# A change to a kernel

A Trainium2 kernel in Tile. Each change is traced through the code before it is run; then its result is given, and at the end why.

## The inputs

From the reference program:

~~~python
D_MODEL = 1024
BATCH = 1
SEQ = 1024
DEPTH = 2
MIX_WIDTH = D_MODEL
PLE_DIM = 256
QBLOCK = 128
EPS = 1e-6
W_A = MIX_WIDTH // 4
POOL_WINDOWS = (2, 4, 8, 16)
N_POOL_GROUPS = 4
POOL_GC = W_A // N_POOL_GROUPS
W_B = MIX_WIDTH - W_A
DV_B = 128
H_B = W_B // DV_B
DK_B = DV_B // 2
B_ROT = DK_B // 4
ROPE_THETA = 500000.0
W_C = MIX_WIDTH // 2
DV_C = 128
H_C = W_C // DV_C
D_NOPE = 128
D_ROPE = 64
DQK_C = D_NOPE + D_ROPE
Q_LORA = 256
KV_LORA = 128
MLA_THETA = 10000.0
W_D = MIX_WIDTH - W_C
DK_D = 128
DV_D = 128
H_D = W_D // DV_D
CONV_K = 4
CHUNK = 64
CONV_CH = H_D * (2 * DK_D + DV_D)
EVEN_WIDTHS = (W_A, W_A, 2 * H_B * DK_B, 2 * H_B * DK_B, H_B * DV_B, W_B)
ODD_WIDTHS = (Q_LORA, KV_LORA, D_ROPE, W_C, CONV_CH, H_D, H_D, W_D)
kernel_name = "hybrid_pool_diffattn_mla_gdn_trunk"
~~~

The reference program's inputs, by name, type and shape:

~~~text
x: float32 [1, 1024, 1024]
p: float32 [2, 1, 1024, 256]
positions: int32 [1, 1024]
norm_g: float32 [2, 1024]
ple_w_gate: float32 [2, 1024, 1024]
ple_w_proj: float32 [2, 256, 1024]
ev_w_in: float32 [1, 1024, 3584]
ev_pool_w: float32 [1, 4, 64, 64]
ev_pool_scale: float32 [1, 256]
ev_q_norm: float32 [1, 64]
ev_k_norm: float32 [1, 64]
ev_lambda: float32 [1, 4, 64]
ev_subln: float32 [1, 128]
ev_w_out: float32 [1, 1024, 1024]
od_w_in: float32 [1, 1024, 3016]
od_q_a_norm: float32 [1, 256]
od_w_uq: float32 [1, 256, 768]
od_kv_a_norm: float32 [1, 128]
od_w_ukv: float32 [1, 128, 1024]
od_q_norm: float32 [1, 192]
od_k_norm: float32 [1, 192]
od_conv_w: float32 [1, 4, 1536]
od_a_log: float32 [1, 4]
od_dt_bias: float32 [1, 4]
od_o_norm: float32 [1, 128]
od_w_out: float32 [1, 1024, 1024]
~~~

## The kernel

This version passes the check below. Parts that the changes do not touch are left out, as marked.

~~~python
import math
from contextlib import ExitStack
import numpy as np
import concourse.bass as bass
import concourse.tile as tile
from concourse import mybir
from concourse._compat import with_exitstack
F32 = mybir.dt.float32
F32R = mybir.dt.float32r
I32 = mybir.dt.int32
AF = mybir.ActivationFunctionType
ALU = mybir.AluOpType
AX = mybir.AxisListType
PSUM = bass.MemoryType.PSUM
DRAM = bass.MemoryType.DRAM
EPS = 1e-6
NEG = -1e30
P = 128
T_ = 1024
D = 1024
NT = T_ // P
KC = D // P
C_ID, C_MASK, C_ONE, C_LE, C_GT, C_INVF, C_ICNT, C_IW = 0, 128, 640, 768, 896, 1024, 1064, 1096
C_END = 1098
LAM_INIT = 0.8 - 0.6 * math.exp(0.0)
BANKS = dict(acc=2, s=2, tr=1, o=1, x=2)
WINDOWS = (2, 4, 8, 16)
ROOT = (8.0 / 3) ** 4
# ... lines 29 to 37 left out
    f32 = np.power(np.float32(10000.0), -np.arange(32, dtype=np.float32) * np.float32(2.0 / 64))
    c[:, C_INVF:C_INVF + 40] = np.concatenate([f8, f32])[None, :]
    for b in range(2):
        for p in range(P):
            w = WINDOWS[2 * b + p // 64]
            c[p, C_ICNT + 16 * b:C_ICNT + 16 * b + 16] = 1.0 / np.minimum(np.arange(16) + 1, w)
            c[p, C_IW + b] = 1.0 / w
    return c
@with_exitstack
def trunk_kernel(ctx, tc, a, out, layers=2):
    nc = tc.nc
    v, s, g, pe, dma = nc.vector, nc.scalar, nc.gpsimd, nc.tensor, nc.sync
    cp = ctx.enter_context(tc.tile_pool(name="const", bufs=1))
    wp = ctx.enter_context(tc.tile_pool(name="weights", bufs=9))
    pp = ctx.enter_context(tc.tile_pool(name="psum", bufs=2, space=PSUM))
    dp = ctx.enter_context(tc.tile_pool(name="scratch", bufs=1, space=DRAM))
    uid = [0]
    pools = {}
    def nm(p):
        uid[0] += 1
        return f"{p}{uid[0]}"
    def open_pool(name, side="left"):
        st = ExitStack()
        p = st.enter_context(tc.tile_pool(name=name, bufs=1, side=side, reuse_waits="tile"))
        return st, p
    def T(tag, bufs, shape=(512,), dt=F32, pool=None, parts=P):
        return (pool or pools["y"]).tile([parts, *shape], dt, tag=tag, bufs=bufs, name=nm(tag))
    def S(tag, n, bufs=4):
        return pools["sm"].tile([P, n], F32, tag="s_" + tag, bufs=bufs, name=nm(tag))
    def bank(tag):
        return pp.tile([P, 512], F32, tag=tag, bufs=BANKS[tag], name=nm(tag))
    def xt():
        return T("x", 32, dt=F32R, pool=pools["x"])
    cst = cp.tile([P, C_END], F32, name="cst")
    ident = cst[:, C_ID:C_ID + P]
    ones = cst[:, C_ONE:C_ONE + P]
    LE, GT = cst[:, C_LE:C_LE + P], cst[:, C_GT:C_GT + P]
    def vec(pool, name, ap, n):
        t = pool.tile([P, n], F32, name=name)
        dma.dma_start(t, ap)
        return t
    def row(pool, name, ap, n):
        t = pool.tile([P, n], F32, name=name)
        dma.dma_start(t, ap.partition_broadcast(P))
        return t
    def rsqrt(x, n, tag):
        y, t = S(tag + "y", n), S("newton", 16, 2)[:, 0:n]
        v.tensor_scalar(y.bitcast(I32), x.bitcast(I32), -0.5, 1597463007.0, ALU.mult, ALU.add)
        for c in (1.0, 9.0 / 64):
            v.tensor_tensor(out=t, in0=y, in1=y, op=ALU.mult)
            v.scalar_tensor_tensor(out=t, in0=t, scalar=c, in1=x, op0=ALU.mult, op1=ALU.mult)
            v.scalar_tensor_tensor(out=t, in0=t, scalar=-10.0 / 3, in1=t, op0=ALU.add, op1=ALU.mult)
            v.scalar_tensor_tensor(out=y, in0=t, scalar=5.0, in1=y, op0=ALU.add, op1=ALU.mult)
        return y
    def mean_rsqrt(ss, n, width, tag):
        m = S(tag + "m", n, 2)
        v.tensor_scalar(m, ss, ROOT / width, ROOT * EPS, ALU.mult, ALU.add)
        return rsqrt(m, n, tag)
    def copy(i, out_, in_):
        if i % 2 == 0:
            s.copy(out_, in_)
        else:
            v.tensor_copy(out_, in_)
    def split(hi, lo, src, scale=None):
        if scale is None:
            s.copy(hi, src)
            v.tensor_tensor(out=lo, in0=src, in1=hi.bitcast(F32), op=ALU.subtract)
        else:
            s.activation(hi, src, AF.Identity, scale=scale)
            v.scalar_tensor_tensor(out=lo, in0=src, scalar=scale, in1=hi.bitcast(F32),
                                   op0=ALU.mult, op1=ALU.subtract)
    def mm3(ps, lh, ll, rh, rl, first, last):
        pe.matmul(ps, lh, rh, start=first, stop=False)
        pe.matmul(ps, lh, rl, start=False, stop=False)
        pe.matmul(ps, ll, rh, start=False, stop=last)
    def stage(src):
        raw = wp.tile([P, 512], F32, tag="raw", bufs=4, name=nm("raw"))
        dma.dma_start(raw, src)
        return raw
    def wload(ap, c0, n, nk=KC, row=0):
        res = []
        for k in range(row, row + nk):
            raw = wp.tile([P, 512], F32, tag="raw", bufs=4, name=nm("raw"))[:, :n]
            hi = wp.tile([P, 512], F32R, tag="hi", name=nm("wh"))[:, :n]
            lo = wp.tile([P, 512], F32R, tag="lo", name=nm("wl"))[:, :n]
            dma.dma_start(raw, ap[k * P:(k + 1) * P, c0:c0 + n])
            split(hi, lo, raw)
            res.append((hi, lo))
        return res
    def proj_tok(act, w, t, n, ps):
        h, c = divmod(t, 4)
        sl = slice(c * P, c * P + P)
        for k in range(len(w)):
            xh, xl = act[k][h]
            mm3(ps[:, :n], xh[:, sl], xl[:, sl], w[k][0][:, :n], w[k][1][:, :n], k == 0, k == len(w) - 1)
    def proj_T(act, w, j, h, ps, order=None):
        sl = slice(j * P, j * P + P)
        ks = order or list(range(len(w)))
        for i, k in enumerate(ks):
            xh, xl = act[k][h]
            mm3(ps, w[k][0][:, sl], w[k][1][:, sl], xh, xl, i == 0, i == len(ks) - 1)
    def token_rstd(sums):
        ps = bank("o")
        for c in range(4):
            pe.matmul(ps[:, c:c + 1], sums[:, c * P:(c + 1) * P], ones[:, 0:1], start=True, stop=True)
        return mean_rsqrt(ps[:, 0:4], 4, D, "tok")
    def token_row(dst, cols, dg):
        v.tensor_tensor(out=dg.rearrange("p (c d) -> p c d", c=4), in0=ident.unsqueeze(1).to_broadcast([P, 4, P]),
                        in1=cols.unsqueeze(2).to_broadcast([P, 4, P]), op=ALU.mult)
        ps = bank("o")
        pe.matmul(ps, ones, dg, start=True, stop=True)
        s.copy(dst, ps)
    def rope_tables(pool, lo, n, tmp, tab=None):
        ct, st = [(tab or pool.tile)([P, NT, 2 * n], F32, name=nm(i)) for i in ("cos", "sin")]
        acc = st.rearrange("p t n -> p (t n)")[:, 0:NT * n]
        fr = ct.rearrange("p t n -> p (t n)")[:, 0:NT * n]
        ang, part, ti = tmp(F32), tmp(F32), tmp(I32)
# ... lines 155 to 178 left out
        for half in range(2):
# ... lines 180 to 182 left out
        return ct, st
    def rope(eng, x, tmp, ct, st, groups, n):
        nt = x.shape[1]
        def tb(t, lo, hi):
            return t[:, :, lo:hi].unsqueeze(2).to_broadcast([P, nt, groups, hi - lo])
        eng.tensor_tensor(out=tmp[:, :, :, 0:n], in0=x[:, :, :, n:2 * n], in1=tb(st, 0, n), op=ALU.mult)
        eng.tensor_tensor(out=tmp[:, :, :, n:2 * n], in0=x[:, :, :, 0:n], in1=tb(st, n, 2 * n), op=ALU.mult)
        eng.tensor_tensor(out=x, in0=x, in1=tb(ct, 0, 2 * n), op=ALU.mult)
        eng.tensor_tensor(out=x, in0=x, in1=tmp, op=ALU.add)
    def softmax_rows(mms, w, scale, m):
# ... lines 193 to 206 left out
        return pm, sums
    def attend(pm, nblk, vals, ps, banks=("tr",)):
        def product(c, pt):
            for blk in range(4 * c, min(4 * c + 4, nblk)):
                pe.matmul(ps, pt[:, (blk % 4) * P:(blk % 4 + 1) * P], vals(blk), start=blk == 0, stop=blk == nblk - 1)
        last = None
# ... lines 213 to 223 left out
    def scratch(n):
        return [[dp.tile([P, 512], F32, name=f"{n}_{k}_{h}") for h in range(2)] for k in range(KC)]
    cat = [scratch("cat0"), scratch("cat1")]
    ple = [scratch("ple0"), scratch("ple1")]
    res1 = scratch("res1")
    rstd = [cp.tile([P, NT], F32, name=f"rstd{i}") for i in range(2)]
    hrstd = [cp.tile([P, NT], F32, name=f"hrstd{i}") for i in range(2)]
    def set_rstd(layer, h, r):
        v.tensor_copy(rstd[layer][:, 4 * h:4 * h + 4], r)
        v.tensor_scalar(hrstd[layer][:, 4 * h:4 * h + 4], r, 0.5, None, ALU.mult)
# ... lines 234 to 236 left out
    PW, PBUFS = [T_ + 16], {0: 2, 1: 1}
# ... lines 238 to 243 left out
    npos = cp.tile([P, 48], F32, name="npos")
    ps = bank("tr")
# ... lines 246 to 252 left out
    def load_x(h, k, sums):
        raw = slots[h][k]
        dma.dma_start(raw, a["xT"][k * P:(k + 1) * P, h * 512:(h + 1) * 512])
        hi, lo = xt(), xt()
        split(hi, lo, raw, ng[:, k:k + 1])
        hn[k][h] = (hi, lo)
        if k == 0:
            s.activation(sums, raw, AF.Square)
        else:
            sq = T("z", 2)
            s.activation(sq, raw, AF.Square)
            v.tensor_tensor(out=sums, in0=sums, in1=sq, op=ALU.add)
    def finish_x(h, sums):
        set_rstd(0, h, token_rstd(sums))
        token_row(rrow[h], rstd[0][:, 4 * h:4 * h + 4], T("sq", 3))
    L = T_ + 16
# ... lines 269 to 271 left out
    def pool_in(ps, j, h):
        if j < 2:
            v.tensor_tensor(out=px[j][:, 16 + 512 * h:528 + 512 * h], in0=ps, in1=rrow[h], op=ALU.mult)
            return
        ag, th = pg[2 * (j - 2) + h], T("z", 2)
        v.tensor_tensor(out=ag, in0=ps, in1=rrow[h], op=ALU.mult)
        s.activation(th, ag, AF.Tanh, scale=0.5)
        v.scalar_tensor_tensor(out=ag, in0=th, scalar=1.0, in1=ag, op0=ALU.add, op1=ALU.mult)
# ... lines 280 to 309 left out
    neglam = yp.tile([P, 1], F32, name="neglam")
# ... lines 311 to 317 left out
    grow = yp.tile([P, 2, 16], F32, name="grow")
    gcol = yp.tile([P, 2], F32, name="gcol")
    v.memset(gcol, 1.0)
    cosq, sinq = [[yp.tile([P, NT, 16], F32, name=nm(n)) for _ in range(2)] for n in ("cosq", "sinq")]
    for j, n in enumerate(("ev_q_norm", "ev_k_norm")):
        dma.dma_start(grow[:, j, :], a[n].rearrange("o d -> (o d)")[0:16].partition_broadcast(P))
        for lo in (0, 64):
# ... lines 325 to 334 left out
    pw = yp.tile([P, 2, P], F32, name="pw")
# ... lines 336 to 341 left out
        def shift_add(dst, src, sh, lo):
            g.tensor_tensor(out=dst[lo:P, sh:L], in0=src[lo:P, sh:L], in1=src[lo:P, 0:L - sh], op=ALU.add)
            g.memset(dst[lo:P, 0:sh], 0.0)
# ... lines 345 to 361 left out
    def even_proj(hd, st):
# ... lines 363 to 394 left out
        def transposes(h):
            Q, K = T("Q", 3, (4, 512), F32R), T("K", 4, (2, 512), F32R)
# ... lines 397 to 418 left out
        transposes(0)
        yield
        products(3)
        norms(1)
        yield
        transposes(1)
        yield
    def even_attn(hd, st):
        o, ss, fac, prob = [None] * 2, [None] * 2, {}, {}
        def scores(i):
            h, c = divmod(i, 4)
            if c == 0:
                o[h], ss[h] = T("o", 2), S("oss", 4)
            w = (i + 1) * P
            qs = slice(c * P, c * P + P)
            pr = []
            for m in range(2):
                def mms(cc, n, ps, m=m):
                    q, k = st["Q"][h], st["K"][cc]
                    pe.matmul(ps[:, 0:n], q[:, m, qs], k[:, m, 0:n], start=True, stop=False)
                    pe.matmul(ps[:, 0:n], q[:, 2 + m, qs], k[:, m, 0:n], start=False, stop=True)
                pr.append(softmax_rows(mms, w, 0.125, m))
            (p0, s0), (p1, s1) = pr
            r0, r1, cc = S("r0", 1), S("r1", 1), S("cc", 1)
            v.reciprocal(r1, s1)
            v.reciprocal(r0, s0)
            v.tensor_scalar(cc, r1, s0, neglam, ALU.mult, ALU.mult)
            v.scalar_tensor_tensor(out=p0[:, 0:w], in0=p1[:, 0:w], scalar=cc, in1=p0[:, 0:w], op0=ALU.mult, op1=ALU.add)
            fac[i], prob[i] = r0, p0
        def values(i):
            h, c = divmod(i, 4)
            qs = slice(c * P, c * P + P)
            po = bank("o")[:, 0:P]
            attend(prob[i], i + 1, lambda blk: st["V"][blk // 4][:, (blk % 4) * P:(blk % 4 + 1) * P], po, ("tr", "x"))
            s.activation(o[h][:, qs], po, AF.Identity, scale=fac[i])
            s.activation(T("th", 2, (P,)), o[h][:, qs], AF.Square, accum_out=ss[h][:, c:c + 1])
            if c < 3:
                return
            r = mean_rsqrt(ss[h], 4, 128, "on")
            v.tensor_tensor(out=r, in0=r, in1=hrstd[0][:, 4 * h:4 * h + 4], op=ALU.mult)
            for c in range(4):
                qs = slice(c * P, c * P + P)
                v.scalar_tensor_tensor(out=o[h][:, qs], in0=o[h][:, qs], scalar=r[:, c:c + 1], in1=st["G"][h][:, qs],
                                       op0=ALU.mult, op1=ALU.mult)
        def finish(h):
            tr = bank("tr")
            for c in range(4):
                qs = slice(c * P, c * P + P)
                pe.transpose(tr[:, qs], o[h][:, qs], ident)
            ct = T("sq", 3)
            s.activation(ct, tr, AF.Identity, scale=subln)
            dma.dma_start(cat[0][2 + hd][h], ct)
        for i in range(NT):
            scores(i)
            if i:
                values(i - 1)
            if i == 6:
                finish(0)
            yield
        values(NT - 1)
        yield
        finish(1)
        yield
    def ple_proj(layer, slot, outs):
        pT = [[None, None] for _ in range(2)]
        for h in range(2):
            for k in range(2):
                hi, lo = slot(), slot()
                split(hi, lo, stage(a["pT"][layer, k * P:(k + 1) * P, h * 512:(h + 1) * 512]))
                pT[k][h] = (hi, lo)
        yield
        for gq in range(2):
            w = wload(a["ple_w_proj"][layer], 512 * gq, 512, nk=2)
            for j in range(4):
                for h in range(2):
                    ps, t = bank("acc"), outs()
                    proj_T(pT, w, j, h, ps)
                    copy(h * (1 - layer), t, ps)
                    dma.dma_start(ple[layer][4 * gq + j][h], t)
                yield
    def fresh():
        return dict(Q=[], K=[], V=[], G=[])
    def step(*gens):
        for it in gens:
            next(it, None)
    st = fresh()
    ahead = even_proj(0, st)
    step(ahead)
    even_pool(0)
    step(ahead)
    even_pool(1)
    step(ahead, ahead)
    done = iter(())
    for hd in range(6):
# ... lines 513 to 516 left out
        else:
            ahead = ple_proj(0, xt, lambda: T("z", 2, (2, 512))[:, 0])
        step(at, at, ahead, late, done, at, at, ahead, at, at, ahead, at, ahead, at, at)
        done = at
    step(done)
    step(*[ahead] * 32)
    ystack.close()
    def out_stage(layer, w_out, res, nxt, beside=None):
        stk, pools["y"] = open_pool(f"out{layer}")
        pools["sm"] = pools["y"] if layer == 0 else gp
        ca = [[None, None] for _ in range(KC)]
        order = [0, 1, 2, 3, 4, 5, 6, 7] if layer == 0 else [4, 5, 6, 7, 0, 1, 2, 3]
        def load_cat(h):
            for k in order:
                hi, lo = xt(), xt()
                split(hi, lo, stage(cat[layer][k][h]))
                ca[k][h] = (hi, lo)
        load_cat(0)
        hp = [[None, None] for _ in range(KC)]
        for gq in range(2):
            w = wload(w_out, 512 * gq, 512)
            for h in range(2):
                if gq == 0 and h == 1:
                    load_cat(1)
                for j in range(4):
                    ps = bank("acc")
                    proj_T(ca, w, j, h, ps, order)
                    jj = 4 * gq + j
                    hi, lo = [T(f"hp{h}", 16, dt=F32R) for _ in range(2)]
                    t, r = T("t", 2), T("ld", 2)
                    dma.dma_start(r, res[jj][h])
                    v.tensor_tensor(out=t, in0=ps, in1=r, op=ALU.add)
                    split(hi, lo, t)
                    hp[jj][h] = (hi, lo)
                if beside and gq == h == 0:
                    beside()
# ... lines 553 to 555 left out
        for gq in range(2):
# ... lines 557 to 585 left out
    def dram_blocks(ap):
        return [[ap[k * P:(k + 1) * P, h * 512:(h + 1) * 512] for h in range(2)] for k in range(KC)]
    outb = dram_blocks(out)
    gstack, gp = open_pool("gdn")
    tab1 = []
    def tables():
        tab1.extend(rope_tables(gp, 8, 32, lambda dt: T("u" if dt == I32 else "th", 2, dt=dt)[:, 0:256]))
# ... lines 593 to 598 left out
    H = 4
    w_in = a["od_w_in"]
    pools["sm"] = gp
    istack, ip = open_pool("inproj")
    pools["y"] = ip
    bstack, bp = open_pool("beside", "right")
    def dscr(n, shape=(512,)):
        return dp.tile([P, *shape], F32, name=n)
    gates = [[dscr(f"gate_{i}_{h}", (4, 512)) for h in range(2)] for i in range(2)]
    qkv = [dscr(f"qkv_{h}", (4, H, 512)) for h in range(2)]
    gsc = {n: [[dscr(f"g{n}_{d}_{h}") for h in range(2)] for d in range(H)] for n in ("q", "kw", "kd", "vb", "L", "QK")}
    xinv = dscr("xinv", (1024,))
    def c3(t):
        return t.rearrange("p (c d) -> p c d", c=4)
    def bc(cols):
        return cols.unsqueeze(2).to_broadcast([P, 4, P])
    latg = ip.tile([P, 384], F32, name="latg")
    dma.dma_start(latg[:, 0:256], a["od_q_a_norm"].rearrange("o d -> (o d)").partition_broadcast(P))
    dma.dma_start(latg[:, 256:384], a["od_kv_a_norm"].rearrange("o d -> (o d)").partition_broadcast(P))
    kr = ip.tile([P, NT, 64], F32, name="kr")
    sskr = ip.tile([P, NT], F32, name="sskr")
    dba = ip.tile([P, NT, 8], F32, name="dba")
    gq = row(ip, "gq", a["od_q_norm"].rearrange("o d -> (o d)"), 192)
    gk = row(ip, "gk", a["od_k_norm"].rearrange("o d -> (o d)"), 192)
    cw = ip.tile([P, 12, 4], F32, name="cw")
    for j in range(4):
        dma.dma_start(cw[:, :, j], a["od_conv_w"][j].rearrange("(b p) -> p b", p=P))
    onorm = vec(gp, "onorm", a["od_o_norm"].rearrange("o d -> d o"), 1)
    alog = row(ip, "alog", a["od_a_log"].rearrange("o d -> (o d)"), 4)
    dtb = row(ip, "dtb", a["od_dt_bias"].rearrange("o d -> (o d)"), 4)
    rrow1 = [ip.tile([P, 512], F32, name=f"rrow1_{h}") for h in range(2)]
    la = [[None, None] for _ in range(3)]
    def latent(w, h):
        lat = [(T("z4", 3, (T_ + 4,), F32R) if h == 0 else T("w4", 3, (T_,), F32R)) for _ in range(3)]
        for k in range(3):
            la[k][h] = (lat[k][:, 0:512], lat[k][:, 512:1024])
        for c in range(4):
            t = 4 * h + c
            cc = slice(c * P, c * P + P)
            ps = bank("acc")
            proj_tok(hn1, w, t, 456, ps)
            z, sq = T("gz", 2, pool=bp), T("nx", 2, (1024,), pool=bp)
            s.activation(z[:, 0:456], ps[:, 0:456], AF.Identity, scale=rstd[1][:, t:t + 1])
            ss, m = S("lss", 2), S("lm", 2)
            s.activation(sq[:, 0:256], z[:, 0:256], AF.Square, accum_out=ss[:, 0:1])
            s.activation(sq[:, 256:384], z[:, 256:384], AF.Square, accum_out=ss[:, 1:2])
            s.activation(sq[:, 384:448], z[:, 384:448], AF.Square, accum_out=sskr[:, t:t + 1])
            g.tensor_tensor(out=kr[:, t, :], in0=z[:, 384:448], in1=gk[:, 128:192], op=ALU.mult)
            g.tensor_copy(dba[:, t, :], z[:, 448:456])
            v.tensor_scalar(m[:, 0:1], ss[:, 0:1], ROOT / 256, ROOT * EPS, ALU.mult, ALU.add)
            v.tensor_scalar(m[:, 1:2], ss[:, 1:2], ROOT / 128, ROOT * EPS, ALU.mult, ALU.add)
            r = rsqrt(m, 2, "lat")
            for i, q in ((0, slice(0, 256)), (1, slice(256, 384))):
                v.scalar_tensor_tensor(out=z[:, q], in0=z[:, q], scalar=r[:, i:i + 1], in1=latg[:, q], op0=ALU.mult, op1=ALU.mult)
            tr = bank("tr")
            for k in range(3):
                pe.transpose(tr[:, k * P:(k + 1) * P], z[:, k * P:(k + 1) * P], ident)
            for k in range(3):
                hi, lo = la[k][h]
                split(hi[:, cc], lo[:, cc], tr[:, k * P:(k + 1) * P])
        token_row(rrow1[h], rstd[1][:, 4 * h:4 * h + 4], T("nx", 2, (1024,), pool=bp)[:, 0:512])
    def latent_weights():
        his = [T(n, 3, dt=F32R) for n in ("cq", "ck", "cv") for _ in range(2)]
        los = [T("sp", 4, dt=F32R) for _ in range(4)] + [T("nx", 2, (1024,), F32R, pool=bp) for _ in range(2)]
        res = []
        for hp in range(2):
            for ap, k, c0, n in ((a["od_w_uq"], 0, 384 * hp, 384), (a["od_w_uq"], 1, 384 * hp, 384), (a["od_w_ukv"], 0, 512 * hp, 512)):
                raw = wp.tile([P, 512], F32, tag="raw", bufs=4, name=nm("raw"))[:, :n]
                dma.dma_start(raw, ap[k * P:(k + 1) * P, c0:c0 + n])
                hi, lo = his[len(res)][:, 0:n], los[len(res)][:, 0:n]
                split(hi, lo, raw)
                res.append((hi, lo))
        return [(res[0:2], res[2:3]), (res[3:5], res[5:6])]
    def mla_qkv(we, h):
        for c in range(4):
            t = 4 * h + c
            for hp in range(2):
                wq, wk = we[hp]
                pq, pk = bank("s"), bank("x")
                proj_tok(la[0:2], wq, t, 384, pq)
                proj_tok(la[2:3], wk, t, 512, pk)
                ss, sq = S("qss", 4), T("sqj", 1, (192,))
                for j in range(2):
                    s.activation(sq, pq[:, 192 * j:192 * j + 192], AF.Square, accum_out=ss[:, j:j + 1])
                    s.activation(sq[:, 0:P], pk[:, P * j:P * j + P], AF.Square, accum_out=ss[:, 2 + j:3 + j])
                v.tensor_scalar(ss[:, 2:4], ss[:, 2:4], sskr[:, t:t + 1], None, ALU.add)
                r = mean_rsqrt(ss, 4, 192, "mla")
                zz = T("zz", 2, (2, 512))
                for j in range(2):
                    v.scalar_tensor_tensor(out=zz[:, j, 128:320], in0=pq[:, 192 * j:192 * j + 192], scalar=r[:, j:j + 1], in1=gq,
                                           op0=ALU.mult, op1=ALU.mult)
                    v.scalar_tensor_tensor(out=zz[:, j, 0:128], in0=pk[:, P * j:P * j + P], scalar=r[:, 2 + j:3 + j],
                                           in1=gk[:, 0:P], op0=ALU.mult, op1=ALU.mult)
                s.copy(zz[:, :, 384:512], pk[:, 256:512].rearrange("p (j d) -> p j d", j=2))
                x, rt = zz[:, :, 256:320], T("rt", 2, (2, 64))
                def tb(tab, lo, hi):
                    return tab[:, t:t + 1, lo:hi].to_broadcast([P, 2, hi - lo])
                g.tensor_tensor(out=rt[:, :, 0:32], in0=x[:, :, 32:64], in1=tb(sin1, 0, 32), op=ALU.mult)
                g.tensor_tensor(out=rt[:, :, 32:64], in0=x[:, :, 0:32], in1=tb(sin1, 32, 64), op=ALU.mult)
                g.tensor_tensor(out=x, in0=x, in1=tb(cos1, 0, 64), op=ALU.mult)
                g.tensor_tensor(out=x, in0=x, in1=rt, op=ALU.add)
                g.tensor_tensor(out=zz[:, :, 320:384], in0=kr[:, t:t + 1, :].to_broadcast([P, 2, 64]),
                                in1=r[:, 2:4].unsqueeze(2).to_broadcast([P, 2, 64]), op=ALU.mult)
                dma.dma_start(qkv[h][:, c, 2 * hp:2 * hp + 2, :], zz)
                yield
    beta, gd = gp.tile([P, H, NT], F32, name="beta"), gp.tile([P, H, NT], F32, name="gd")
    egc, egr, egl = [gp.tile([P, H * NT], F32, name=n) for n in ("egc", "egr", "egl")]
    qscale = gp.tile([P, H * NT], F32, name="qscale")
    def decay():
        db = dba[:, :, 0:4].rearrange("p t h -> p h t")
        da = dba[:, :, 4:8].rearrange("p t h -> p h t")
        xs, e, den, s2, ser = [ip.tile([P, H, NT], F32, name=f"g_{n}") for n in ("x", "e", "den", "s2", "ser")]
        s.activation(beta, db, AF.Tanh, scale=0.5)
        v.tensor_scalar(beta, beta, 0.5, 0.5, ALU.mult, ALU.add)
        v.tensor_tensor(out=xs, in0=da, in1=dtb.unsqueeze(2).to_broadcast([P, H, NT]), op=ALU.add)
        v.tensor_scalar(e, xs, -1.0, None, ALU.mult)
        v.tensor_tensor(out=e, in0=e, in1=xs, op=ALU.min)
        s.activation(e, e, AF.Exp)
        v.tensor_scalar(den, e, 2.0, None, ALU.add)
        v.reciprocal(den, den)
        v.tensor_tensor(out=e, in0=e, in1=den, op=ALU.mult)
        v.tensor_tensor(out=s2, in0=e, in1=e, op=ALU.mult)
        v.memset(ser, 1.0 / 19)
        for n in range(17, 0, -2):
            v.tensor_tensor(out=ser, in0=ser, in1=s2, op=ALU.mult)
            v.tensor_scalar(ser, ser, 1.0 / n, None, ALU.add)
        v.scalar_tensor_tensor(out=ser, in0=ser, scalar=2.0, in1=e, op0=ALU.mult, op1=ALU.mult)
        v.scalar_tensor_tensor(out=ser, in0=xs, scalar=0.0, in1=ser, op0=ALU.max, op1=ALU.add)
        ea = S("ea", 4)
        s.activation(ea, alog, AF.Exp)
        v.tensor_scalar(ea, ea, -1.0, None, ALU.mult)
        v.tensor_tensor(out=gd, in0=ser, in1=ea.unsqueeze(2).to_broadcast([P, H, NT]), op=ALU.mult)
        for m, dst in ((LE, egc), (GT, egr), (ones, egl)):
            ps = bank("o")
            pe.matmul(ps[:, 0:32], m, gd.rearrange("p h t -> p (h t)"), start=True, stop=True)
            s.activation(dst, ps[:, 0:32], AF.Exp)
    def conv_half(w, zps, outs, hd, h):
        for j in range(3):
            b = 3 * hd + j
            if h == 0:
                zps.append(T("z4", 3, (T_ + 4,)))
                g.memset(zps[j][:, 0:3], 0.0)
            zp = zps[j]
            ps = bank("acc")
            proj_T(hn1, w, j, h, ps)
            v.tensor_tensor(out=zp[:, 3 + 512 * h:515 + 512 * h], in0=ps, in1=rrow1[h], op=ALU.mult)
            o, th = T(("cq", "ck", "cv")[j], 3), T("gz", 2, pool=bp)
            s.activation(o, zp[:, 512 * h:512 * h + 512], AF.Identity, scale=cw[:, b, 0:1])
            for tap in range(1, 4):
                v.scalar_tensor_tensor(out=o, in0=zp[:, 512 * h + tap:512 * h + tap + 512], scalar=cw[:, b, tap:tap + 1],
                                       in1=o, op0=ALU.mult, op1=ALU.add)
            s.activation(th, o, AF.Tanh, scale=0.5)
            v.scalar_tensor_tensor(out=o, in0=th, scalar=1.0, in1=o, op0=ALU.add, op1=ALU.mult)
            outs.append(o)
            if j == 0:
                dma.dma_start(gsc["q"][hd][h], o)
            yield
    def gate_proj(i):
        w = wload(w_in, 456 + 1536 + 512 * i, 512)
        for t in range(NT):
            ps = bank("acc")
            proj_tok(hn1, w, t, 512, ps)
            th, z = T("gz", 2, pool=bp), wp.tile([P, 512], F32, tag="raw", bufs=4, name=nm("gate"))
            s.activation(th, ps, AF.Tanh, scale=hrstd[1][:, t:t + 1])
            s.activation(z, ps, AF.Identity, scale=hrstd[1][:, t:t + 1])
            v.scalar_tensor_tensor(out=th, in0=th, scalar=1.0, in1=z, op0=ALU.add, op1=ALU.mult)
            dma.dma_start(gates[i][t // 4][:, t % 4, :], th)
            yield
    def gdn_prep(hd, h, q, k, vT):
        cs = slice(hd * NT + 4 * h, hd * NT + 4 * h + 4)
        bh = beta[:, hd, 4 * h:4 * h + 4]
        kt, qt, m = bank("x"), bank("x"), S("gm", 8)
        for i, (dst, src) in enumerate(((kt, k), (qt, q))):
            for c in range(4):
                pe.transpose(dst[:, c * P:(c + 1) * P], src[:, c * P:(c + 1) * P], ident)
            for c in range(4):
                s.activation(T("sqj", 1, (192,))[:, 0:P], dst[:, c * P:(c + 1) * P], AF.Square, accum_out=m[:, 4 * i + c:4 * i + c + 1])
        gg = T("w4", 3, (T_,))
        gs, ge = gg[:, 0:512], gg[:, 512:1024]
        g.tensor_tensor(out=c3(gs), in0=GT.unsqueeze(1).to_broadcast([P, 4, P]), in1=bc(gd[:, hd, 4 * h:4 * h + 4]), op=ALU.mult)
        ps = bank("x")
        for c in range(4):
            pe.matmul(ps[:, c * P:(c + 1) * P], gs[:, c * P:(c + 1) * P], LE, start=True, stop=True)
        s.activation(ge, ps, AF.Exp)
        for dst, cmp in ((gs, ALU.is_gt), (ge, ALU.is_ge)):
            g.affine_select(out=c3(dst), in_=c3(ge), pattern=[[0, 4], [1, P]], compare_op=cmp, fill=0.0, base=0,
                            channel_multiplier=-1)
        v.tensor_scalar(m, m, ROOT, 4 * ROOT * EPS, ALU.mult, ALU.add)
        r = rsqrt(m, 8, "gdn")
        rk = r[:, 0:4]
        w0, w2, hn_ = [S(n, 4) for n in ("gw0", "gw2", "ghn")]
        v.tensor_tensor(out=w0, in0=rk, in1=rk, op=ALU.mult)
        v.tensor_tensor(out=w0, in0=w0, in1=bh, op=ALU.mult)
        v.tensor_tensor(out=w2, in0=w0, in1=egr[:, cs], op=ALU.mult)
        v.scalar_tensor_tensor(out=hn_, in0=m[:, 0:4], scalar=0.5 / ROOT, in1=rk, op0=ALU.mult, op1=ALU.mult)
        v.tensor_scalar(qscale[:, cs], r[:, 4:8], 128.0 ** -0.5, None, ALU.mult)
        yield
        kw, kd, vb, QK, L = [T("sp", 4) for _ in range(5)]
        for dst, col, n in ((kw, egc[:, cs], "kw"), (kd, w2, "kd")):
            v.tensor_tensor(out=c3(dst), in0=c3(kt), in1=bc(col), op=ALU.mult)
            dma.dma_start(gsc[n][hd][h], dst)
        tr = bank("x")
        for c in range(4):
            pe.transpose(tr[:, c * P:(c + 1) * P], vT[:, c * P:(c + 1) * P], ident)
        v.tensor_tensor(out=c3(vb), in0=c3(tr), in1=bc(hn_), op=ALU.mult)
        dma.dma_start(gsc["vb"][hd][h], vb)
        yield
        for n, dst, mul, gam in (("L", L, k, gs), ("QK", QK, q, ge)):
            ps = bank("x")
            for c in range(4):
                cc = slice(c * P, c * P + P)
                pe.matmul(ps[:, cc], k[:, cc], mul[:, cc], start=True, stop=True)
            for c in range(4):
                cc = slice(c * P, c * P + P)
                v.scalar_tensor_tensor(out=dst[:, cc], in0=ps[:, cc], scalar=w0[:, c:c + 1], in1=gam[:, cc],
                                       op0=ALU.mult, op1=ALU.mult)
            dma.dma_start(gsc[n][hd][h], dst)
        block_load(nt, hd, h)
        yield
    def block_rows(hd, h, b):
        p = 16 * (2 * hd + h) + 4 * b
        return slice(p, p + 4)
    def block_load(N, hd, h):
        for b in range(4):
            q = slice(32 * b, 32 * b + 32)
            dma.dma_start(N[block_rows(hd, h, b)].rearrange("c (j i) -> c j i", j=32),
                          c3(gsc["L"][hd][h])[q, :, q].rearrange("j c i -> c j i"))
    def block_solve(nt):
        xf = T("nx", 2, (1024,), pool=bp)
        N, X = [t.rearrange("p (j i) -> p j i", j=32) for t in (nt, xf)]
        tm = T("tm", 1, (256,), pool=bp)
        g.memset(xf, 0.0)
        g.memset(xf[:, 0:1024:33], 1.0)
        for j in range(31):
            nr, ncol = j + 1, 31 - j
            t = tm[:, 0:nr * ncol].rearrange("p (a i) -> p a i", a=nr)
            v.tensor_tensor(out=t, in0=X[:, 0:nr, j:j + 1].to_broadcast([P, nr, ncol]),
                            in1=N[:, j:j + 1, j + 1:32].to_broadcast([P, nr, ncol]), op=ALU.mult)
            v.tensor_tensor(out=X[:, 0:nr, j + 1:32], in0=X[:, 0:nr, j + 1:32], in1=t, op=ALU.subtract)
        dma.dma_start(xinv, xf)
    def G(tag, bufs, shape=(512,)):
        return T(tag, bufs, shape, pool=pools["scan"])
    def gdn_solve(hd, h):
        L, U = G("L", 2), G("U", 2)
# ... lines 843 to 853 left out
        UB = c3(wk[64:96, 0:128])
# ... lines 855 to 860 left out
        ps = bank("acc")
# ... lines 862 to 876 left out
        ps = bank("acc")
# ... lines 878 to 894 left out
    def gdn_load(pair, h, st):
        for hd in pair:
            vb, kw = gdn_solve(hd, h)
            kd, QK, q = G("kd", 3), G("QK", 3), G("q", 3)
            for t, src in ((kd, gsc["kd"][hd][h]), (QK, gsc["QK"][hd][h]), (q, gsc["q"][hd][h])):
                dma.dma_start(t, src)
            st[hd] = (vb, kw, kd, QK, q)
            yield
    def gdn_half(pair, h, st):
        for hd in pair:
            st[hd] = (*st[hd], G("od", 2))
        for c in range(4):
            yield
            cc = slice(c * P, c * P + P)
            for hd in pair:
                vb, kw, kd, QK, q, od = st[hd]
                n = hd * NT + 4 * h + c
                Sm = state[hd]
                p1 = bank("x")
# ... lines 914 to 916 left out
                else:
                    pe.matmul(p1[:, 0:P], kw[:, cc], Sm, start=True, stop=True)
                    pe.matmul(p1[:, P:2 * P], q[:, cc], Sm, start=True, stop=True)
                    vn, t1 = G("vn", 2, (P,)), G("t1", 2, (P,))
                    v.tensor_tensor(out=vn, in0=vb[:, cc], in1=p1[:, 0:P], op=ALU.subtract)
                    s.activation(t1, p1[:, P:2 * P], AF.Identity, scale=egc[:, n:n + 1])
                pe.matmul(p2[:, P:2 * P], kd[:, cc], vn, start=True, stop=True)
                pe.matmul(p2[:, 0:P], QK[:, cc], vn, start=True, stop=True)
                S2 = G(f"S{hd % 2}", 2, (P,))
                if Sm is None:
                    v.tensor_copy(S2, p2[:, P:2 * P])
                    s.copy(od[:, cc], p2[:, 0:P])
                else:
                    v.scalar_tensor_tensor(out=S2, in0=Sm, scalar=egl[:, n:n + 1], in1=p2[:, P:2 * P], op0=ALU.mult, op1=ALU.add)
                    v.tensor_tensor(out=od[:, cc], in0=t1, in1=p2[:, 0:P], op=ALU.add)
                state[hd] = S2
        yield
        for hd in pair:
            od = st[hd][-1]
            qs = qscale[:, hd * NT + 4 * h:hd * NT + 4 * h + 4]
            gt_ = G("gt", 2)
            dma.dma_start(c3(gt_), gates[1][h][:, :, hd * P:(hd + 1) * P])
            ss, m = S("sss", 4), S("sm", 4)
            for c in range(4):
                cc = slice(c * P, c * P + P)
                s.activation(G("t1", 2, (P,)), od[:, cc], AF.Square, accum_out=ss[:, c:c + 1])
            v.tensor_tensor(out=m, in0=qs, in1=qs, op=ALU.mult)
            v.tensor_tensor(out=m, in0=m, in1=ss, op=ALU.mult)
            r = mean_rsqrt(m, 4, 128, "sn")
            v.tensor_tensor(out=r, in0=r, in1=qs, op=ALU.mult)
            tr = bank("x")
            for c in range(4):
                cc = slice(c * P, c * P + P)
                v.scalar_tensor_tensor(out=od[:, cc], in0=od[:, cc], scalar=r[:, c:c + 1], in1=gt_[:, cc], op0=ALU.mult, op1=ALU.mult)
                pe.transpose(tr[:, cc], od[:, cc], ident)
            ct = G("ct", 2)
            s.activation(ct, tr, AF.Identity, scale=onorm)
            dma.dma_start(cat[1][4 + hd][h], ct)
    def mla_prep(hd, st, banks=("acc",)):
        nb = 0
        for h in range(2):
            z = T("z", 1, (4, 384), pool=mp)
            Q, K, V = T("Q", 3, (3, 512), F32R, mp), T("K", 3, (4, 512), F32R, mp), T("V", 4, pool=mp)
            for n, t in (("Q", Q), ("K", K), ("V", V)):
                st[n].append(t)
            dma.dma_start(z, qkv[h][:, :, hd, 0:384])
            dma.dma_start(c3(V), qkv[h][:, :, hd, 384:512])
            yield
            rot = [wp.tile([P, 512], F32R, tag=n, name=nm("rot")) for n in ("hi", "lo")]
            for lo, hi_, lo_ in ((2 * P, *rot), (0, K[:, 2], K[:, 3]), (P, Q[:, 1], Q[:, 2])):
                ps = bank(banks[nb % len(banks)])
                nb += 1
                for c in range(4):
                    pe.transpose(ps[:, c * P:(c + 1) * P], z[:, c, lo:lo + P], ident)
                split(hi_, lo_, ps)
            for i, t in enumerate(rot):
                dma.dma_start(Q[64 * i:64 * i + 64, 0].bitcast(F32), t[0:64].bitcast(F32))
                for q in (slice(0, 64), slice(64, P)):
                    dma.dma_start(K[q, i].bitcast(F32), t[64:128].bitcast(F32))
            yield
    def mla_attn(hd, st):
        gate, og, fac, prob = [None] * 2, [None] * 2, {}, {}
        def scores(i):
            h, c = divmod(i, 4)
            if c == 0:
                gate[h], og[h] = T("gt", 2), T("og", 2)
                dma.dma_start(c3(gate[h]), gates[0][h][:, :, hd * P:(hd + 1) * P])
            qs = slice(c * P, c * P + P)
            def mms(cc, n, ps):
                q, k = st["Q"][h], st["K"][cc]
                pe.matmul(ps[:, 0:n], q[:, 1, qs], k[:, 2, 0:n], start=True, stop=False)
                pe.matmul(ps[:, 0:n], q[:, 1, qs], k[:, 3, 0:n], start=False, stop=False)
                pe.matmul(ps[:, 0:n], q[:, 2, qs], k[:, 2, 0:n], start=False, stop=False)
                pe.matmul(ps[:, 0:n], q[:, 0, qs], k[:, 0, 0:n], start=False, stop=False)
                pe.matmul(ps[:, 0:n], q[:, 0, qs], k[:, 1, 0:n], start=False, stop=True)
            pm, s0 = softmax_rows(mms, (i + 1) * P, 192.0 ** -0.5, i % 2)
            r0 = S("r0", 1)
            v.reciprocal(r0, s0)
            fac[i], prob[i] = r0, pm
        def values(i):
            h, c = divmod(i, 4)
            qs = slice(c * P, c * P + P)
            po = bank("o")[:, 0:P]
            attend(prob[i], i + 1, lambda blk: st["V"][blk // 4][:, (blk % 4) * P:(blk % 4 + 1) * P], po,
                   ("tr", "x") if hd == H - 1 else ("tr",))
            v.scalar_tensor_tensor(out=og[h][:, qs], in0=po, scalar=fac[i], in1=gate[h][:, qs], op0=ALU.mult, op1=ALU.mult)
            if c < 3:
                return
            tr = bank("tr")
            for c in range(4):
                qs = slice(c * P, c * P + P)
                pe.transpose(tr[:, qs], og[h][:, qs], ident)
            ct = T("ct", 1)
            s.copy(ct, tr)
            dma.dma_start(cat[1][hd][h], ct)
        for i in range(NT):
            scores(i)
            if i:
                values(i - 1)
            yield
        values(NT - 1)
        yield
    w = wload(w_in, 0, 456)
    for h in range(2):
        latent(w, h)
    krt = T("gz", 2, pool=bp).rearrange("p (t o d) -> p t o d", o=1, d=64)
    rope(g, kr.unsqueeze(2), krt, cos1, sin1, 1, 32)
    decay()
    we = latent_weights()
    def both():
        for h in range(2):
            yield from mla_qkv(we, h)
    qkvs, gp0, gp1 = both(), gate_proj(0), gate_proj(1)
    for _ in range(NT):
        step(qkvs, gp0, qkvs)
    step(gp0)
    nt = T("nx", 2, (1024,), pool=bp)
    prep = iter(())
    for hd in range(H):
        w, zps = wload(w_in, 456 + 384 * hd, 384), []
        for h in range(2):
            outs = []
            cv = conv_half(w, zps, outs, hd, h)
            step(cv, prep, cv, prep, cv, prep, prep)
            prep = gdn_prep(hd, h, *outs)
    step(gp1, prep, gp1, prep, gp1, prep, prep)
    istack.close()
    istack, mp = open_pool("mla")
    fstack, fp = open_pool("embed")
    fill = ple_proj(1, lambda: T("pT", 8, dt=F32R, pool=fp), lambda: wp.tile([P, 512], F32, tag="raw", bufs=4, name=nm("ple")))
    step(fill)
    block_solve(nt)
    PW[0], PBUFS[1] = T_, 1
    PBUFS[0] = 2
    st = dict(Q=[], K=[], V=[])
    ahead = mla_prep(0, st, ("s", "x"))
    step(ahead, gp1, gp1, ahead, gp1, ahead, gp1, ahead, gp1)
    bstack.close()
    xstack.close()
    sstack, pools["scan"] = open_pool("scan", "right")
    def gdn():
        parts = [(pair, h, {}) for pair in ((0, 1), (2, 3)) for h in range(2)]
        yield from gdn_load(*parts[0])
        for n, part in enumerate(parts):
            ahead = gdn_load(*parts[n + 1]) if n < 3 else iter(())
            for i, _ in enumerate(gdn_half(*part)):
                if i in (1, 3):
                    step(ahead)
                yield
        sstack.close()
    rec = gdn()
    step(*[fill] * 8)
    fstack.close()
    astack, pools["y"] = open_pool("attn")
    for hd in range(H):
# ... lines 1072 to 1087 left out
def _turn_parts():
    import decimal
    decimal.getcontext().prec = 60
    x = 1 / (2 * decimal.Decimal("3.14159265358979323846264338327950288419716939937510582097494"))
    parts = []
    for _ in range(4):
        f = float(x)
        e = math.frexp(f)[1]
        q = math.floor(f * 2.0 ** (16 - e)) * 2.0 ** (e - 16)
        parts.append(q)
        x -= decimal.Decimal(q)
    return parts
TURN_PARTS = _turn_parts()
# ... lines 1101 to 1115 left out
        for part in range(3):
# ... lines 1117 to 1128 left out
def kernel(**inputs):
# ... lines 1130 to 1134 left out
    for name, arr in layout(inputs).items():
        arrays[f"in_{name}"] = arr
        args[name] = nc.dram_tensor(f"in_{name}", arr.shape, mybir.dt.from_np(arr.dtype), kind="ExternalInput").ap()
    out = nc.dram_tensor("out_T", (D, T_), F32, kind="ExternalOutput").ap()
# ... lines 1139 to 1143 left out
~~~

## The check

Each version is built for the chip and then run in the instruction-level simulator with its race detector on. The run must end, and the outputs must be finite and agree with the reference within bounds. A version can fail by a data race, a semaphore race, a deadlock, NaN or inf, wrong values, a read of memory that it has not written, or a refusal by the build. The simulator fills memory that was never written with NaN and refuses most reads of bytes that still belong to an earlier tile. Tile gives a tile its slot at its first write; tiles of one tag take their slots in the order in which the code first writes them, while other ready work may be reordered; a deadlock over slots is found when the kernel is built.

## Change 1, to the kernel above

~~~diff
--- before.py
+++ after.py
@@ -47,6 +47,7 @@
 def trunk_kernel(ctx, tc, a, out, layers=2):
     nc = tc.nc
     v, s, g, pe, dma = nc.vector, nc.scalar, nc.gpsimd, nc.tensor, nc.sync
+    put = nc.scalar
     cp = ctx.enter_context(tc.tile_pool(name="const", bufs=1))
     wp = ctx.enter_context(tc.tile_pool(name="weights", bufs=9))
     pp = ctx.enter_context(tc.tile_pool(name="psum", bufs=2, space=PSUM))
@@ -467,7 +468,7 @@
                 pe.transpose(tr[:, qs], o[h][:, qs], ident)
             ct = T("sq", 3)
             s.activation(ct, tr, AF.Identity, scale=subln)
-            dma.dma_start(cat[0][2 + hd][h], ct)
+            put.dma_start(cat[0][2 + hd][h], ct)
         for i in range(NT):
             scores(i)
             if i:
@@ -480,22 +481,29 @@
         finish(1)
         yield
     def ple_proj(layer, slot, outs):
-        pT = [[None, None] for _ in range(2)]
-        for h in range(2):
+        def half(h):
+            res = []
             for k in range(2):
                 hi, lo = slot(), slot()
                 split(hi, lo, stage(a["pT"][layer, k * P:(k + 1) * P, h * 512:(h + 1) * 512]))
-                pT[k][h] = (hi, lo)
-        yield
-        for gq in range(2):
-            w = wload(a["ple_w_proj"][layer], 512 * gq, 512, nk=2)
-            for j in range(4):
-                for h in range(2):
-                    ps, t = bank("acc"), outs()
-                    proj_T(pT, w, j, h, ps)
-                    copy(h * (1 - layer), t, ps)
-                    dma.dma_start(ple[layer][4 * gq + j][h], t)
-                yield
+                res.append(((hi, lo),) * 2)
+            return res
+        pT = half(0)
+        w = []
+        yield
+        for h in range(2):
+            for j in range(8):
+                if h == 0 and j % 4 == 0:
+                    w.append(wload(a["ple_w_proj"][layer], 128 * j, 512, nk=2))
+                if h == 0 and j == 4:
+                    nxt = half(1)
+                ps, t = bank("acc"), outs()
+                proj_T(pT, w[j // 4], j % 4, h, ps)
+                s.copy(t, ps)
+                put.dma_start(ple[layer][j][h], t)
+                if j % 2:
+                    yield
+            pT = nxt
     def fresh():
         return dict(Q=[], K=[], V=[], G=[])
     def step(*gens):
@@ -672,17 +680,21 @@
     def mla_qkv(we, h):
         for c in range(4):
             t = 4 * h + c
+            ss, sq, pqk = S("qss", 8), T("sqj", 1, (192,)), []
             for hp in range(2):
                 wq, wk = we[hp]
-                pq, pk = bank("s"), bank("x")
+                pq, pk = [bank(n) for n in (("s", "x"), ("s", "x"), ("tr", "o"))[(2 * t + hp) % 3]]
+                pqk.append((pq, pk))
                 proj_tok(la[0:2], wq, t, 384, pq)
                 proj_tok(la[2:3], wk, t, 512, pk)
-                ss, sq = S("qss", 4), T("sqj", 1, (192,))
                 for j in range(2):
-                    s.activation(sq, pq[:, 192 * j:192 * j + 192], AF.Square, accum_out=ss[:, j:j + 1])
-                    s.activation(sq[:, 0:P], pk[:, P * j:P * j + P], AF.Square, accum_out=ss[:, 2 + j:3 + j])
-                v.tensor_scalar(ss[:, 2:4], ss[:, 2:4], sskr[:, t:t + 1], None, ALU.add)
-                r = mean_rsqrt(ss, 4, 192, "mla")
+                    n = 4 * hp + j
+                    s.activation(sq, pq[:, 192 * j:192 * j + 192], AF.Square, accum_out=ss[:, n:n + 1])
+                    s.activation(sq[:, 0:P], pk[:, P * j:P * j + P], AF.Square, accum_out=ss[:, n + 2:n + 3])
+                v.tensor_scalar(ss[:, 4 * hp + 2:4 * hp + 4], ss[:, 4 * hp + 2:4 * hp + 4], sskr[:, t:t + 1], None, ALU.add)
+            rr = mean_rsqrt(ss, 8, 192, "mla")
+            for hp in range(2):
+                (pq, pk), r = pqk[hp], rr[:, 4 * hp:4 * hp + 4]
                 zz = T("zz", 2, (2, 512))
                 for j in range(2):
                     v.scalar_tensor_tensor(out=zz[:, j, 128:320], in0=pq[:, 192 * j:192 * j + 192], scalar=r[:, j:j + 1], in1=gq,
@@ -704,6 +716,9 @@
     beta, gd = gp.tile([P, H, NT], F32, name="beta"), gp.tile([P, H, NT], F32, name="gd")
     egc, egr, egl = [gp.tile([P, H * NT], F32, name=n) for n in ("egc", "egr", "egl")]
     qscale = gp.tile([P, H * NT], F32, name="qscale")
+    gdp = [gp.tile([P, H, NT], F32R, name=n) for n in ("gdh", "gdl")]
+    GTr = ip.tile([P, P], F32R, name="GTr")
+    s.copy(GTr, GT)
     def decay():
         db = dba[:, :, 0:4].rearrange("p t h -> p h t")
         da = dba[:, :, 4:8].rearrange("p t h -> p h t")
@@ -732,6 +747,7 @@
             ps = bank("o")
             pe.matmul(ps[:, 0:32], m, gd.rearrange("p h t -> p (h t)"), start=True, stop=True)
             s.activation(dst, ps[:, 0:32], AF.Exp)
+        split(*gdp, gd)
     def conv_half(w, zps, outs, hd, h):
         for j in range(3):
             b = 3 * hd + j
@@ -754,7 +770,9 @@
                 dma.dma_start(gsc["q"][hd][h], o)
             yield
     def gate_proj(i):
-        w = wload(w_in, 456 + 1536 + 512 * i, 512)
+        w, last = wload(w_in, 456 + 1536 + 512 * i, 512), None
+        def store(t, th):
+            put.dma_start(gates[i][t // 4][:, t % 4, :], th)
         for t in range(NT):
             ps = bank("acc")
             proj_tok(hn1, w, t, 512, ps)
@@ -762,8 +780,11 @@
             s.activation(th, ps, AF.Tanh, scale=hrstd[1][:, t:t + 1])
             s.activation(z, ps, AF.Identity, scale=hrstd[1][:, t:t + 1])
             v.scalar_tensor_tensor(out=th, in0=th, scalar=1.0, in1=z, op0=ALU.add, op1=ALU.mult)
-            dma.dma_start(gates[i][t // 4][:, t % 4, :], th)
+            if last:
+                store(*last)
+            last = t, th
             yield
+        store(*last)
     def gdn_prep(hd, h, q, k, vT):
         cs = slice(hd * NT + 4 * h, hd * NT + 4 * h + 4)
         bh = beta[:, hd, 4 * h:4 * h + 4]
@@ -773,12 +794,14 @@
                 pe.transpose(dst[:, c * P:(c + 1) * P], src[:, c * P:(c + 1) * P], ident)
             for c in range(4):
                 s.activation(T("sqj", 1, (192,))[:, 0:P], dst[:, c * P:(c + 1) * P], AF.Square, accum_out=m[:, 4 * i + c:4 * i + c + 1])
+        gg, ps = T("w4", 3, (T_,), F32R), bank("x")
+        for i, part in enumerate(gdp):
+            gi = gg[:, 512 * i:512 * i + 512]
+            g.tensor_tensor(out=c3(gi), in0=LE.unsqueeze(1).to_broadcast([P, 4, P]),
+                            in1=bc(part[:, hd, 4 * h:4 * h + 4].bitcast(F32)), op=ALU.mult)
+            pe.matmul(ps, GTr, gi, start=i == 0, stop=i == 1)
         gg = T("w4", 3, (T_,))
         gs, ge = gg[:, 0:512], gg[:, 512:1024]
-        g.tensor_tensor(out=c3(gs), in0=GT.unsqueeze(1).to_broadcast([P, 4, P]), in1=bc(gd[:, hd, 4 * h:4 * h + 4]), op=ALU.mult)
-        ps = bank("x")
-        for c in range(4):
-            pe.matmul(ps[:, c * P:(c + 1) * P], gs[:, c * P:(c + 1) * P], LE, start=True, stop=True)
         s.activation(ge, ps, AF.Exp)
         for dst, cmp in ((gs, ALU.is_gt), (ge, ALU.is_ge)):
             g.affine_select(out=c3(dst), in_=c3(ge), pattern=[[0, 4], [1, P]], compare_op=cmp, fill=0.0, base=0,
@@ -951,7 +974,7 @@
                 pe.transpose(tr[:, cc], od[:, cc], ident)
             ct = G("ct", 2)
             s.activation(ct, tr, AF.Identity, scale=onorm)
-            dma.dma_start(cat[1][4 + hd][h], ct)
+            put.dma_start(cat[1][4 + hd][h], ct)
     def mla_prep(hd, st, banks=("acc",)):
         nb = 0
         for h in range(2):
@@ -962,7 +985,7 @@
             dma.dma_start(z, qkv[h][:, :, hd, 0:384])
             dma.dma_start(c3(V), qkv[h][:, :, hd, 384:512])
             yield
-            rot = [wp.tile([P, 512], F32R, tag=n, name=nm("rot")) for n in ("hi", "lo")]
+            rot = [T("rot", 2, dt=F32R, pool=mp) for _ in range(2)]
             for lo, hi_, lo_ in ((2 * P, *rot), (0, K[:, 2], K[:, 3]), (P, Q[:, 1], Q[:, 2])):
                 ps = bank(banks[nb % len(banks)])
                 nb += 1
@@ -1008,7 +1031,7 @@
                 pe.transpose(tr[:, qs], og[h][:, qs], ident)
             ct = T("ct", 1)
             s.copy(ct, tr)
-            dma.dma_start(cat[1][hd][h], ct)
+            put.dma_start(cat[1][hd][h], ct)
         for i in range(NT):
             scores(i)
             if i:
@@ -1043,7 +1066,7 @@
     istack.close()
     istack, mp = open_pool("mla")
     fstack, fp = open_pool("embed")
-    fill = ple_proj(1, lambda: T("pT", 8, dt=F32R, pool=fp), lambda: wp.tile([P, 512], F32, tag="raw", bufs=4, name=nm("ple")))
+    fill = ple_proj(1, lambda: T("pT", 6, dt=F32R, pool=fp), lambda: wp.tile([P, 512], F32, tag="raw", bufs=4, name=nm("ple")))
     step(fill)
     block_solve(nt)
     PW[0], PBUFS[1] = T_, 1
~~~

### Trace

1. The diff, in order:
 - `put = nc.scalar`: a name for the ACT queue; used for the printed stores of `cat` and `ple` and for the gate stores.
 - `ple_proj`: `half(h)` builds one half of `pT`; both weight loads are kept in `w`; the loop becomes h outer, j inner; copies are all on ACT. Tags x or pT, raw, hi/lo, acc, and z for layer 0's outputs.
 - `mla_qkv`: one `ss` of 8 columns and one `sq` per t; banks s/x or tr/o; one `mean_rsqrt` for both hp.
 - `gdp` (gp pool), `GTr` (ip pool), `split(*gdp, gd)` in `decay`.
 - `gate_proj`: each store is held back by one trip, with a final `store(*last)` after the loop.
 - `gdn_prep`: an F32R `gg` in tag w4, and two full-bank matmuls in place of four.
 - `mla_prep`: `rot` moves from wp hi/lo to mp tag "rot", 2 bufs.
 - pT bufs go from 8 to 6.

2. Stores on the ACT queue. `put.dma_start(cat[0][2 + hd][h], ct)` is a plain copy SBUF to DRAM with no cast and no transpose. The Trainium skill's DMA page lets ACT issue such HWDGE copies. Tile derives the waits from the tiles, so a store waits for its producer and a later slot user waits for the store.

3. `ple_proj` indices. `res.append(((hi, lo),) * 2)` makes `act[k][0]` and `act[k][1]` the same pair, so `proj_T(pT, w[j // 4], j % 4, h, ps)` works for both h. Weight columns start at 128*0 = 0 and 128*4 = 512. Destinations are `ple[layer][j][h]`, j 0..7. `nxt` is set at h=0, j=4, before `pT = nxt`. There is one yield at the start and 4 per h, so 9 nexts reach the last yield. Layer 1 has `step(fill)` plus `*[fill] * 8`, which is 9. Layer 0 gets 32 extra. Every tile is stored.

4. Does pT with 6 slots deadlock? `half(0)` takes 4 tiles, and `half(1)` k=0 takes slots 5 and 6. Its k=1 pair waits for tiles 1 and 2, which are read until the matmul of h=0, j=7. That matmul needs an acc bank, freed by the copy for j=5 into t5. Raw order is W0, W1, H0, H1, t4, t5, t6, t7, with 4 slots. t4 and t5 can use the slots of W0 and W1, which the weight splits free. Only H1 is held by the waiting split. So matmuls j=4..7 can proceed with the copies of j=4 and j=5, which are ready work and may pass the blocked split. No cycle appears.

5. hi/lo: `w` now holds 4 of 9 slots through h=1. `rot` no longer takes hi/lo slots, and later weight loads come after the ple work in code. Space: pT loses 2 x 2 KiB and "rot" gains 2 x 2 KiB while both pools are open, so that sum is unchanged. The total with the attn pool cannot be formed, since tags in `softmax_rows` and `attend` are left out.

6. `mla_qkv` banks. (2t+hp)%3 gives t=0: (s,x),(s,x); t=1: (tr,o),(s,x); t=2: (s,x),(tr,o); t=3: as t=0. The most that one t holds is two s and two x (bufs 2 each), or one of each kind. Columns: q sums at 4hp+j, k sums at 4hp+2+j, `sskr` is added to 4hp+2:4hp+4, and `rr[:, 4 * hp:4 * hp + 4]` matches the reads r[:, j], r[:, 2+j], r[:, 2:4]. All 8 columns are written before `mean_rsqrt`. The yield remains in the second hp loop: 16 in all against `step(qkvs, gp0, qkvs)` 8 times. It holds.

7. `gdn_prep` algebra. Before: out[i,j] = sum over p of GT[p,i] g[p] LE[p,j]. After: `pe.matmul(ps, GTr, gi, ...)` gives sum over p of GT[p,i] LE[p,j] (hi+lo)[p], the same sum. N is 512 fp32, one bank, start at i=0 and stop at i=1. `GTr` is written by `s.copy(GTr, GT)` before any prep; `gdp` is written in `decay()`, called before the preps. Both stay open until after the last prep.

8. Is `gs` read before a write? The old first write was the product with GT; now `ge` is written by Exp, and the first `affine_select` writes all of `gs` from `ge`. w4 has 3 slots, and one prep runs at a time (3 yields, 4 nexts), so the two tiles per prep fit. The third `bank("x")` reuses qt's bank after its Square reads, as before in order. GpSimd touches SBUF only here.

9. `gate_proj` trips. Trip t=0: th0 computed, `last` is None, no store, `last = t, th`, yield. Trip t=1: th1 computed, `store(*last)` stores th0, yield. Trip t=7: th7 computed, th6 stored, yield. Only a ninth next runs the final `store(*last)` for th7. Slots: gz has 2; th(t+2) waits for the store of th(t), which is already issued. No deadlock.

10. Is the ninth next made? gp0: 8 in `for _ in range(NT)`, then `step(gp0)`: 9, so th7 is stored in gates[0]. gp1: `step(gp1, prep, gp1, prep, gp1, prep, prep)` has 3. `step(ahead, gp1, gp1, ahead, gp1, ahead, gp1, ahead, gp1)` has 5. That totals 8, which sufficed when the store preceded the yield. `bstack.close()` follows directly and closes the pool of `gz`, where th7 lives. Lines 1072 to 1087 are left out; a step of gp1 there would use a tile of a closed pool, and the old code had no work left in gp1 to step.

11. The consequence. The t=7 store is `gates[1][1][:, 3, :]`, so that 512-column part of the DRAM scratch `gate_1_1` gets no writer. The reader is `dma.dma_start(c3(gt_), gates[1][h][:, :, hd * P:(hd + 1) * P])` in `gdn_half` at h=1, for every hd. It takes c=3 too. The scratch pool has one uniquely named tile per name, so these bytes belong to no earlier tile and hold the NaN fill. Then, if nothing stops the run at that load, `in1=gt_[:, cc]` at c=3 multiplies od by NaN, and the transposes and `cat[1][4 + hd][1]` carry it into the output stage for tokens 896 to 1023.

12. Weighing. Build-time matters (pT at 6, banks, w4) close on the slot counts above; the riskiest left is space, small and partly unseen. The missing store is certain on every schedule, since the instruction is never emitted. It is a read of unwritten scratch, and with the stated fill it should be met as NaN on the way to the output; a refusal of the read itself is the next likeliest form.

Verdict before the run: it produces NaN or inf (chance of passing: 4 in 100).

### Result

The version produced NaN or inf.

~~~text
NonfiniteError: gate_1_1_7623 has 16384 nan elements, 25%
~~~

## Trying a fix

Steps 10 and 11 found this fault. The load of one head from `gate_1_1` covers 128 x 4 x 128 = 65536 elements; its c=3 part is 128 x 128 = 16384, the message's 25%. A repair must supply the ninth next of `gp1` before `bstack.close()`.

~~~diff
--- before.py
+++ after.py
@@ -1074,5 +1074,5 @@
     st = dict(Q=[], K=[], V=[])
     ahead = mla_prep(0, st, ("s", "x"))
-    step(ahead, gp1, gp1, ahead, gp1, ahead, gp1, ahead, gp1)
+    step(ahead, gp1, gp1, ahead, gp1, ahead, gp1, ahead, gp1, gp1)
     bstack.close()
     xstack.close()
~~~

The nexts of `gp1` become 3 + 6 = 9, so `store(*last)` writes `gates[1][1][:, 3, :]` while the pool of `gz` is still open. `gp0` already has nine, and the `ple_proj` counts close. The extra next issues one store and takes no new tile or bank, so a deadlock or space fault is unlikely. The remaining risk is a fault in the scan, attention or output stage that the stopped run had not reached. Chance of passing: 90 in 100.

The patched version passed the check.

The run confirms that a ninth `next` of `gp1` cures the fault; the patched version was not run on a chip. "A repair must supply the ninth next" is too strong: a `store(*last)` before trip 7's `yield` would serve with eight. The patch gives up nothing of the change: stores stay one trip behind on the ACT queue. No other printed generator needs the mend. No hunk is proven alone.

## Why change 1 failed

Code after a generator's last `yield` is issued only by one `next` more than there are yields, and closing a pool does not supply it. Before the change, `gate_proj` issued each trip's store ahead of that trip's `yield` and had nothing after the loop, so eight calls were enough for `gp1`.

A chip would be harmed too (not run): the scan's gates for the last 128 tokens would be whatever the DRAM scratch held, since no instruction writes those bytes.

The trace in hindsight. The trace's forecast was right, and by the real cause. Step 10 decided it with the count of nexts, and step 11 named the buffer and the chunk.

Step 10 left open whether lines 1072 to 1087 step `gp1` again; the result settles that no such step supplied the store before the read. Step 5's space total could not be formed. The failing run's getting as far as a NaN in the gates shows that the build accepted the space and the pT slots of step 4. The patched version passed with the bank choices, the new `gdn_prep` product and the stores on ACT unchanged.

To carry over. When a generator's work is moved from before its `yield` to a later trip or past its loop, count the `next` calls each instance receives: one driven exactly as many times as it yields never runs its tail.
